# A change to a kernel

A Trainium2 kernel in raw Bass. Each change is traced through the code before it is run; then its result is given, and at the end why.

## The inputs

From the reference program:

~~~python
D_MODEL = 1024
BATCH = 1
SEQ = 256
DEPTH = 2
CTX_LEN = 256
GRID_W = 64
CHUNK = 128
BRANCH_W = 512
N_BRANCH = 3
N_HEADS_RWKV = 8
HEAD_DIM_RWKV = BRANCH_W // N_HEADS_RWKV
DECAY_LORA = 64
AAA_LORA = 64
MV_LORA = 32
GATE_LORA = 128
N_HEADS_RET = 4
HEAD_DIM_RET = BRANCH_W // N_HEADS_RET
N_HEADS_HGRN = 4
HEAD_DIM_HGRN = BRANCH_W // N_HEADS_HGRN
D_FF = 4 * D_MODEL
ROPE_BASE = 10000.0
NORM_EPS = 1e-6
RWKV_LN_EPS = 64e-5
L2_EPS = 1e-12
RWKV_SIZES = (BRANCH_W, BRANCH_W, BRANCH_W, DECAY_LORA, DECAY_LORA, AAA_LORA, AAA_LORA, GATE_LORA)
N_RWKV_IN = 3 * BRANCH_W + 2 * DECAY_LORA + 2 * AAA_LORA + GATE_LORA
N_RET_IN = 4 * BRANCH_W
N_HGRN_IN = 5 * BRANCH_W
N_GATE_IN = N_BRANCH * D_MODEL
N_IN = N_RWKV_IN + N_RET_IN + N_HGRN_IN + N_GATE_IN
kernel_name = 'hybrid_rwkv7_retnet_hgrn2_prefix_dit'
~~~

The reference program's inputs, by name, type and shape:

~~~text
x: float32 [1, 256, 1024]
c: float32 [1, 1024]
ctx: float32 [1, 256, 1024]
c_ctx: float32 [1024]
ada_w: float32 [2, 1024, 6144]
ada_b: float32 [2, 6144]
norm1_w: float32 [2, 1024]
norm2_w: float32 [2, 1024]
w_in: float32 [2, 1024, 9600]
rwkv_mu: float32 [2, 1920]
rwkv_w0: float32 [2, 2, 512]
rwkv_w_up: float32 [2, 2, 64, 512]
rwkv_a0: float32 [2, 2, 512]
rwkv_a_up: float32 [2, 2, 64, 512]
rwkv_g_up: float32 [2, 128, 512]
rwkv_k_k: float32 [2, 512]
rwkv_k_a: float32 [2, 512]
rwkv_r_k: float32 [2, 512]
rwkv_lnx_w: float32 [2, 512]
rwkv_lnx_b: float32 [2, 512]
rwkv_v0: float32 [1, 512]
rwkv_v_down: float32 [1, 1024, 32]
rwkv_v_up: float32 [1, 32, 512]
ret_decay: float32 [2, 2, 4]
hgrn_lb: float32 [2, 2, 512]
hgrn_norm_w: float32 [2, 512]
w_branch: float32 [2, 3, 512, 1024]
w_out: float32 [2, 1024, 1024]
mlp_w1: float32 [2, 1024, 4096]
mlp_w2: float32 [2, 4096, 1024]
final_norm_w: float32 [1024]
~~~

## The kernel

This version passes the check below. Parts that the changes do not touch are left out, as marked.

~~~python
import numpy as np
import concourse.bass as bass
import concourse.mybir as mybir
from contextlib import ExitStack
F32 = mybir.dt.float32
F32R = mybir.dt.float32r
U32 = mybir.dt.uint32
ALU = mybir.AluOpType
ACT = mybir.ActivationFunctionType
P = 128
D = 1024
KT = D // P
N = 512
NC = 256
L = 2
BW = 512
NT = BW // P
# ... lines 18 to 27 left out
K_ID, K_ONE, K_BONE, K_CENTRE = 0, 128, 256, 384
# ... lines 29 to 47 left out
Y = [0, 2048, 4096]
# ... lines 49 to 54 left out
RW_D = [4096, 11776]
RW_SCR, RW_KK, RW_SQ, RW_KS, RW_VT = 19456, 21504, 22016, 22528, 23040
# ... lines 57 to 62 stand in the diff
WORK = 29440
COND = RW_W + 1536
# ... lines 65 to 67 left out
ADA_AT = {
    ("start", 0): [(0, 0), (0, 1), (0, 2), (0, 3)],
    ("rk", 0, 0): [(0, 4)], ("rk", 0, 1): [(0, 5)], ("rk", 0, 2): [(0, 6)], ("rk", 0, 3): [(0, 7)],
    ("kk", 0, 0): [(0, 8)], ("values", 0, 0): [(0, 9)], ("level1", 0, 0): [(0, 10)], ("level3", 0, 0): [(0, 11)],
    ("kk", 0, 1): [(1, 0)], ("values", 0, 1): [(1, 1)], ("level1", 0, 1): [(1, 2)], ("level3", 0, 1): [(1, 3)],
    ("kk", 0, 2): [(1, 4)], ("values", 0, 2): [(1, 5)], ("level1", 0, 2): [(1, 6)], ("level3", 0, 2): [(1, 7)],
    ("kk", 0, 3): [(1, 8)], ("values", 0, 3): [(1, 9)], ("level1", 0, 3): [(1, 10)], ("level3", 0, 3): [(1, 11)],
# ... lines 75 to 107 left out
        self.sem, self.name, self.log, self.known, self.n = ctx.enter_context(nc.semaphore(name)), name, log, known, 0
    def step(self, key=None, by=1):
        self.n += by
        if key is not None:
            self.also(key)
        return by
# ... lines 114 to 116 left out
    def at(self, *key):
        if self.known is None:
            return 1
        name, n = self.known[key]
        assert name == self.name, (key, name, self.name)
        return n
class Banks:
    def __init__(self, psum, first, n, width, steps, known, loaded, held):
        self.psum, self.first, self.n, self.width, self.steps, self.known = psum, first, n, width, steps, known
        self.loaded, self.held, self.where, self.before = loaded, held, {}, []
        self.turn = 0
    def start_at(self, i):
        self.turn = i
# ... lines 130 to 133 left out
        self.before = sorted({self.held[i] for i in range(b, b + self.width) if i in self.held}, key=str)
# ... lines 135 to 139 left out
        drained = [self.known[("drained", *key)] for key in self.before]
        return [(self.steps[name].sem, n) for name, n in drained]
    def get(self, *key):
        b = self.first + self.where[key] * self.width
        return self.psum[:, 512 * b:512 * (b + self.width)]
def build_program(nc, known, wts, wsm, vec, con, rcon, xin, xscr, vscr, out):
    log = {}
    with ExitStack() as ctx:
# ... lines 148 to 156 left out
        vfirst = sb("v_first", [P, NT, N])
# ... lines 158 to 160 left out
        work = sb("work", [P, WORK])
        cond = work[:, COND:COND + CW * KT]
        psum = ctx.enter_context(nc.psum_tensor("psum", [P, 4096], F32))
        def same_place(of, name, shape, at=0):
# ... lines 165 to 178 left out
        big_filled, wide_filled = counter("big_filled"), counter("wide_filled")
# ... lines 180 to 186 left out
        vec_rwkv, act_rwkv, pool_rwkv = counter("vec_rwkv"), counter("act_rwkv"), counter("pool_rwkv")
        vec_hgrn, act_hgrn, pool_hgrn = counter("vec_hgrn"), counter("act_hgrn"), counter("pool_hgrn")
# ... lines 189 to 198 left out
        def banks(first, n, width=1):
            return Banks(psum, first, n, width, steps, known, loaded_vectors, held)
        big, first, second = banks(0, 4), banks(0, 1), banks(1, 1)
        wide, low_pair = banks(2, 1, 2), banks(0, 1, 2)
        mid = banks(4, 2)
        outb = banks(6, 2)
# ... lines 205 to 212 left out
        def wk(off, n=N):
            return work[:, off:off + n]
# ... lines 215 to 220 left out
        def pcol(l, name, i=0, n=1):
            o = l * NPL + COL[name] + i
            return par[:, o:o + n]
# ... lines 224 to 228 left out
        bones = kcol(K_BONE, P)
        eps = {"rms": kcol(K_EPS, 1), "ln": kcol(K_EPS + 1, 1), "l2": kcol(K_EPS + 2, 1)}
        segs = [(0, 0, NC), (1, NC, N)]
        def by_blocks(at, other, b, n, within=1):
# ... lines 233 to 257 left out
        def _(eng):
# ... lines 259 to 263 left out
            def split(*key):
                i, n = slot_at[key], split_at[key]
                eng.wait_ge(vec_split.sem, vec_split.at("weights split", n))
                return high[:, n % HIGHS, :], ring_r[:, i % RING, :]
# ... lines 268 to 274 left out
            def project(pool, filled, w, key, t0=0, tiles=range(KT)):
                if 0 in tiles:
                    pool.fill(*key)
                    for free in pool.freed():
                        eng.wait_ge(*free)
                ps = pool.get(*key)[:, 0:N - t0]
                for k in tiles:
                    last = rounded(ps, w, (normed_hi[:, k, t0:N], hT_r[:, k, t0:N]), k, k == 0, k == KT - 1)
                if KT - 1 in tiles:
                    last.then_inc(filled.sem, filled.step(key))
# ... lines 285 to 317 left out
            def sum_over(lhs, rhs, key, n=N):
                ps = big.fill(*key)
                for free in big.freed():
                    eng.wait_ge(*free)
                mm(ps[:, 0:n], lhs, rhs, start=True, stop=True).then_inc(big_filled.sem, big_filled.step(key))
# ... lines 323 to 371 left out
                eng.wait_ge(act_cond.sem, act_cond.at("drained", "ada rows", l_, g))
# ... lines 373 to 380 left out
            for l in range(L):
# ... lines 382 to 389 left out
                for what, c in ret_order:
# ... lines 391 to 418 left out
                        eng.wait_ge(vec_ret.sem, vec_ret.at("drained", "rA", l, c, 2))
                        eng.wait_ge(act_ret.sem, act_ret.at("drained", "rv tile", l, 3))
# ... lines 421 to 428 left out
                    if what == "N":
                        eng.wait_ge(pool_ret.sem, pool_ret.at("ret squared", l, c))
                        tile_sum(wk(RT_O + 512)[:, lo:N], ("rN", l, c), w)
                big.start_at(3 * l)
                for j in range(3 if l == 0 else 4):
                    project(big, big_filled, split("small", l, j), ("small", l, j), lo if j == 2 else 0)
# ... lines 435 to 437 left out
                def low_rank(c, d):
                    q = slice(64 * d, 64 * d + 64)
                    for j, n in enumerate(("zw", "za")):
                        ps = big.fill(n, l, c, d)
                        for free in big.freed():
                            eng.wait_ge(*free)
                        last = mm(ps, work[q, RW_W + 512 * j + P * c:RW_W + 512 * j + P * c + P],
                                  work[q, RW_SMALL + 512 * j:RW_SMALL + 512 * j + N], start=True, stop=True)
# ... lines 446 to 458 stand in the diff
                    if l > 0:
                        eng.wait_ge(act_rwkv.sem, act_rwkv.at("drained", "small", l, 3))
                        ps = first.fill("vgate", l, c)
                        for free in first.freed():
                            eng.wait_ge(*free)
                        last = mm(ps, wsm_up(work, wcol), work[0:32, RW_VD:RW_VD + N], start=True, stop=True)
                        last.then_inc(big_filled.sem, big_filled.step(("vgate", l, c)))
                    modulation("kk", l, c)
                    vsrc = (lambda q, m: vfirst[q, c, 64 * m:64 * m + 64]) if l == 0 else (
                        lambda q, m: work[q, RW_RKV + 1024 + 64 * m:RW_RKV + 1024 + 64 * m + 64])
# ... lines 469 to 472 left out
                    for d in range(2):
# ... lines 474 to 476 left out
                        eng.wait_ge(pool_rwkv.sem, pool_rwkv.at("b ready", l, c, d))
# ... lines 478 to 505 left out
                        eng.wait_ge(vec_rwkv.sem, vec_rwkv.at("drained", "gk", l, c, d))
                        eng.wait_ge(act_rwkv.sem, act_rwkv.at("drained", "vT", l, c))
# ... lines 508 to 522 left out
                            eng.wait_ge(act_rwkv.sem, act_rwkv.at("drained", "Z", l, c, d, j))
# ... lines 524 to 540 left out
                        eng.wait_ge(vec_rwkv.sem, vec_rwkv.at("drained", "dR", l, c, d, 5))
# ... lines 542 to 552 left out
                        eng.wait_ge(act_rwkv.sem, act_rwkv.at("drained", "uk", l, c, d))
# ... lines 554 to 583 left out
                    for i in range(M):
# ... lines 585 to 588 left out
                                eng.wait_ge(vec_rwkv.sem, vec_rwkv.at("drained", "pt", l, c, d))
                            if 0 < i < M - 1:
                                eng.wait_ge(vec_rwkv.sem, vec_rwkv.at("S", l, c, d, i))
                                last = added(mid.get("dS", l, c, d), d, m, m, cell(B + MT), lambda q, m: work[q, B + YK + 64 * i:B + YK + 64 * i + 64], False)
                                last.then_inc(mid_filled.sem, mid_filled.step(("dS", l, c, d, i)))
                        for d in range(2):
# ... lines 595 to 598 left out
                            ps = outb.get("O", l, c, d)
# ... lines 600 to 602 left out
                                eng.wait_ge(vec_rwkv.sem, vec_rwkv.at("S", l, c, d, i))
                            if i == max(m0, 1):
                                eng.wait_ge(vec_rwkv.sem, vec_rwkv.at("drained", "rr", l, c, d))
                            if i > 0:
# ... lines 607 to 614 stand in the diff
                    eng.wait_ge(vec_rwkv.sem, vec_rwkv.at("bonus terms", l, c))
# ... lines 616 to 623 stand in the diff
                    for free in mid.freed():
                        eng.wait_ge(*free)
# ... lines 626 to 631 left out
                def hlevel(h, j):
# ... lines 633 to 636 left out
                    if j < 7:
                        eng.wait_ge(act_hgrn.sem, act_hgrn.at("level keys", l, h, j))
# ... lines 639 to 660 left out
                    eng.wait_ge(act_hgrn.sem, act_hgrn.at("drained", "hl", l, h, 7))
                    eng.wait_ge(act_hgrn.sem, act_hgrn.at("drained", "hl", l, h, 8))
                    if h == 0:
                        eng.wait_ge(act_hgrn.sem, act_hgrn.at("drained", "hi tile", l, 3))
# ... lines 665 to 695 left out
                eng.wait_ge(act_hgrn.sem, act_hgrn.at("drained", "hf", l, 3, 3))
                for f in range(KT):
                    for b in range(3):
                        gate = split("ga", l, f, b)
# ... lines 700 to 769 left out
        def _(eng):
            tt, ts, stt, cp = (nc.vector.tensor_tensor, nc.vector.tensor_scalar, nc.vector.scalar_tensor_tensor,
# ... lines 772 to 781 left out
                        vec_hgrn.sem, vec_hgrn.step(("drained", "hd", l, h) if half else None))
# ... lines 783 to 811 left out
                eng.wait_ge(act_norm.sem, act_norm.at("rms", l, which))
# ... lines 813 to 884 left out
            def modulation_columns(l_, g):
                eng.wait_ge(out_filled.sem, out_filled.at("ada columns", l_, g))
                ps = side.get("ada columns", l_, g)[:, 0:32].rearrange("p (j i s) -> p i j s", j=4, s=2)
                bias = pcol(l_, "adab", 16 * g, 16).rearrange("p (i j s) -> p i j s", j=4, s=1).broadcast_to([P, 4, 4, 2])
                dst = mods[l_][:, 16 * g:16 * g + 16, :].rearrange("p (i j) s -> p i j s", j=4)
                tt(dst, ps, bias, ALU.add).then_inc(vec_cond.sem, vec_cond.step(("drained", "ada columns", l_, g)))
# ... lines 891 to 909 left out
            for l in range(L):
# ... lines 911 to 930 left out
                            eng.wait_ge(act_ret.sem, act_ret.at("drained", n, l, c))
# ... lines 932 to 975 left out
                                        wk(S + 128 - 128 * i, 256), ALU.mult).then_inc(vec_ret.sem, vec_ret.step(("drained", "rA", l, c, 2) if i else None))
# ... lines 977 to 985 left out
                        eng.wait_ge(act_ret.sem, act_ret.at("drained", "rg", l, c))
# ... lines 987 to 989 left out
                def mix(i, dst, key):
                    eng.wait_ge(act_rwkv.sem, act_rwkv.at("raw", l, i))
                    raw = RW_SCR
                    ctx = wants_context(l, i)
                    grid = wk(raw + 258, 396).rearrange("p (r t) -> p r t", t=66)
                    sides = wk(raw + 1166, NC)
                    tt(sides.rearrange("p (r t) -> p r t", t=GRID), grid[:, 1:5, 0:64], grid[:, 1:5, 2:66], ALU.add).then_inc(
                        vec_rwkv.sem, vec_rwkv.step())
                    eng.wait_ge(vec_rwkv.sem, vec_rwkv.n)
                    eng.wait_ge(act_rwkv.sem, act_rwkv.at("own part", l, i))
                    stt(dst[:, NC:N], sides, dcol(D_QMU + i), dst[:, NC:N], ALU.mult, ALU.add).then_inc(vec_rwkv.sem, vec_rwkv.step())
                    eng.wait_ge(vec_rwkv.sem, vec_rwkv.n)
                    eng.wait_ge(pool_rwkv.sem, pool_rwkv.at("neighbours", l, i))
                    if ctx:
                        stt(dst[:, 0:NC], wk(raw + 654, NC), dcol(D_HMU + i), dst[:, 0:NC], ALU.mult, ALU.add).then_inc(vec_rwkv.sem, vec_rwkv.step())
                        eng.wait_ge(vec_rwkv.sem, vec_rwkv.n)
                    stt(dst[:, NC:N], wk(raw + 654 + NC, NC), dcol(D_QMU + i), dst[:, NC:N], ALU.mult, ALU.add).then_inc(vec_rwkv.sem, vec_rwkv.step(key))
                    eng.wait_ge(vec_rwkv.sem, vec_rwkv.n)
# ... lines 1008 to 1018 left out
                def low_rank_parts(c):
                    for d in range(2):
# ... lines 1021 to 1024 left out
                        nc.vector.tensor_tensor_scan(G, msk, sg, 0.0, ALU.mult, ALU.add).then_inc(vec_rwkv.sem, vec_rwkv.step(("decay sums", l, c, d)))
                        eng.wait_ge(vec_rwkv.sem, vec_rwkv.n)
                    for d in range(2):
                        B = RW_D[d]
                        eng.wait_ge(act_rwkv.sem, act_rwkv.at("a sigmoid", l, c, d))
                        ts(wk(B + KTI), wk(B + BT), pcol(l, "ka", c), dcol(D_OMKA + c), ALU.mult, ALU.add).then_inc(vec_rwkv.sem, vec_rwkv.step())
                        eng.wait_ge(vec_rwkv.sem, vec_rwkv.n)
                def decayed(c):
                    tt(ks, wk(RW_D[0] + KTI)[:, lo:N], wk(RW_D[1] + KTI)[:, lo:N], ALU.add).then_inc(vec_rwkv.sem, vec_rwkv.step())
                    eng.wait_ge(vec_rwkv.sem, vec_rwkv.n)
                    for d in range(2):
                        B = RW_D[d]
                        eng.wait_ge(act_rwkv.sem, act_rwkv.at("decays", l, c, d))
                        tt(wk(B + BT), wk(B + BT), wk(B + ABT), ALU.mult).then_inc(vec_rwkv.sem, vec_rwkv.step())
# ... lines 1039 to 1052 stand in the diff
                        eng.wait_ge(vec_rwkv.sem, vec_rwkv.n)
                    weights_low(split_at["rw", l, c, 2] + 1)
                    mix(c, r, ("mixed", l, c))
                    eng.wait_ge(act_rwkv.sem, act_rwkv.at("kk rms", l, c))
                    tt(wk(RW_KK), wk(RW_KK), wk(RW_SQ), ALU.mult).then_inc(vec_rwkv.sem, vec_rwkv.step(("kk ready", l, c)))
                    eng.wait_ge(vec_rwkv.sem, vec_rwkv.n)
                    for d in range(2):
                        B = RW_D[d]
                        kk3, W3 = chunks(RW_KK), chunks(B + WW)
# ... lines 1062 to 1065 left out
                        tt(chunks(B + KR, 64, 64, 128, m0), chunks(RW_RKV, m0=m0), chunks(B + WW)[:, m0:, :], ALU.mult).then_inc(
                            vec_rwkv.sem, vec_rwkv.step(("prepared", l, c, d)))
                        eng.wait_ge(vec_rwkv.sem, vec_rwkv.n)
                    def values():
                        mix(8 + c, vv, ("mixed", l, 8 + c))
                        if l == 0:
# ... lines 1072 to 1084 stand in the diff
                        eng.wait_ge(mid_filled.sem, mid_filled.at("tb", l, c, d))
                        tt(chunks(B + BT), chunks(B + LT), over_chunks(kcol(K_LEV, 64), 64), ALU.mult).then_inc(vec_rwkv.sem, vec_rwkv.step(("level", l, c, d, 0)))
                        eng.wait_ge(vec_rwkv.sem, vec_rwkv.n)
                        tt(chunks(B + RR), ident64(kc), chunks(B + BT), ALU.subtract).then_inc(vec_rwkv.sem, vec_rwkv.step(("R first", l, c, d)))
                        eng.wait_ge(vec_rwkv.sem, vec_rwkv.n)
                        vec_rwkv.also(("T transposed", l, c, d, 0))
                        nc.vector.transpose(wk(B + TT), wk(B + RR)).then_inc(vec_rwkv.sem, vec_rwkv.step(("T", l, c, d, 0)))
                        eng.wait_ge(vec_rwkv.sem, vec_rwkv.n)
                    for d in range(2):
                        B = RW_D[d]
# ... lines 1095 to 1098 left out
                        tt(chunks(B + ABT, m0=m0), ps[:, m0:, 64:128], over_chunks(kcol(K_INCL + 64 * d, 64), 64, m0), ALU.mult).then_inc(vec_rwkv.sem, vec_rwkv.step(("drained", "gb", l, c, d)))
# ... lines 1100 to 1108 left out
                        tt(chunks(B + AKT, m0=m0), ps[:, m0:, 64:128], over_chunks(kcol(K_INCL + 64 * d, 64), 64, m0), ALU.mult).then_inc(vec_rwkv.sem, vec_rwkv.step(("drained", "gk", l, c, d)))
# ... lines 1110 to 1113 left out
                    for j in range(1, 6):
                        for d in range(2):
# ... lines 1116 to 1118 left out
                            tt(wk(B + o), wk(B + o), mid.get(n, l, c, d, j), ALU.subtract).then_inc(vec_rwkv.sem, vec_rwkv.step(("drained", n, l, c, d, j)))
                            eng.wait_ge(vec_rwkv.sem, vec_rwkv.n)
                            if j < 5:
                                vec_rwkv.also(("T", l, c, d, j))
                                nc.vector.transpose(wk(B + RR), wk(B + TT)).then_inc(vec_rwkv.sem, vec_rwkv.step(("T transposed", l, c, d, j)))
                                eng.wait_ge(vec_rwkv.sem, vec_rwkv.n)
                        if j == 2:
                            tt(ks, ks, k[:, lo:N], ALU.mult).then_inc(vec_rwkv.sem, vec_rwkv.step())
                            eng.wait_ge(vec_rwkv.sem, vec_rwkv.n)
                            stt(ks, ks, pcol(l, "rk", c), r[:, lo:N], ALU.mult, ALU.mult).then_inc(vec_rwkv.sem, vec_rwkv.step(("bonus terms", l, c)))
# ... lines 1129 to 1132 left out
                    for d in range(2):
                        B = RW_D[d]
                        eng.wait_ge(mid_filled.sem, mid_filled.at("pt", l, c, d))
                        tt(chunks(B + MT), ident64(kc), big.get("pt", l, c, d).rearrange("p (m t) -> p m t", t=64),
                                    ALU.add).then_inc(vec_rwkv.sem, vec_rwkv.step(("drained", "pt", l, c, d)))
                        eng.wait_ge(vec_rwkv.sem, vec_rwkv.n)
                    for i in range(M - 1):
                        for d in range(2):
# ... lines 1141 to 1144 left out
                            ts(wk(B + YK + 64 * (i + 1), 64), mid.get("dS", l, c, d)[:, 64 * m:64 * m + 64],
                                        work[:, B + WW + e:B + WW + e + 1], None, ALU.mult).then_inc(vec_rwkv.sem, vec_rwkv.step(("S", l, c, d, i + 1)))
# ... lines 1147 to 1149 left out
                        if i == 0:
                            for d in range(2):
                                B = RW_D[d]
                                eng.wait_ge(mid_filled.sem, mid_filled.at("rr", l, c, d))
                                tt(chunks(B + KR, 64, 64, 128, m0), chunks(B + KR, 64, 64, 128, m0),
# ... lines 1155 to 1180 stand in the diff
                    else:
                        weights_low(split_at["rw", l, c, 2] + 4)
                for what, h, i in hgrn_order():
                    if what == "P" and i == 1:
                        weights_low(split_at["hf" if h[0] < 4 else "hi", l, *(h if h[0] < 4 else h[1:])] + HIGHS)
                    if what == "P" and h[0] < 4 and h[1] == 2 and i == 1:
                        h = h[0]
                        eng.wait_ge(act_hgrn.sem, act_hgrn.at("hq silu", l, h))
                        for dd in range(2):
                            tt(wk(HG_Q_of(dd, h))[:, lo:N], wk(HG_T + 512 * (h % 2))[:, lo:N], wk(HG_F + 2048 * dd + 512 * h)[:, lo:N],
                               ALU.mult).then_inc(vec_hgrn.sem, vec_hgrn.step(("hq ready", l, h) if dd else None))
# ... lines 1192 to 1244 left out
                        eng.wait_ge(act_merge.sem, act_merge.at("drained", "ga", l, f, b))
# ... lines 1246 to 1278 left out
                            vec_mlp.sem, vec_mlp.step(("drained", "m1", l, f)))
# ... lines 1280 to 1297 left out
        def _(eng):
# ... lines 1299 to 1305 left out
            def rsqrt(done, dst, ps, scale, e, key, drained):
                act(dst, ps, ACT.Ln, bias=eps[e], scale=scale).then_inc(done.sem, done.step(drained))
                eng.wait_ge(done.sem, done.n)
                act(dst, dst, ACT.Exp, scale=-0.5).then_inc(done.sem, done.step(key))
                eng.wait_ge(done.sem, done.n)
# ... lines 1311 to 1334 left out
                        eng.wait_ge(vec_merge.sem, vec_merge.at("drained", "ot", l, k))
# ... lines 1336 to 1338 left out
                        eng.wait_ge(vec_mlp.sem, vec_mlp.at("drained", "m2", before, k))
# ... lines 1340 to 1375 left out
                    act_cond.sem, act_cond.step(("drained", "ada rows", l_, g)))
# ... lines 1377 to 1387 left out
            for l in range(L):
# ... lines 1389 to 1405 left out
                    act(wk(RT_V + 512 * i), dense.get("rv tile", l, i), ACT.Copy).then_inc(act_ret.sem, act_ret.step(("drained", "rv tile", l, i)))
# ... lines 1407 to 1420 left out
                                    act_ret.sem, act_ret.step(("drained", n, l, c) if to.start else None))
# ... lines 1422 to 1450 left out
                def raw(i, dst, ps, key):
                    if i != 12:
                        eng.wait_ge(vec_rwkv.sem, vec_rwkv.at("mixed", l, last_mixed[0]))
# ... lines 1454 to 1456 left out
                    if wants_context(l, i):
                        act(wk(RW_SCR + 1, NC), ps[:, 0:NC], ACT.Copy).then_inc(act_rwkv.sem, act_rwkv.step())
                        eng.wait_ge(act_rwkv.sem, act_rwkv.n)
                    act(grid, latent, ACT.Copy).then_inc(act_rwkv.sem, act_rwkv.step(("raw", l, i)))
# ... lines 1461 to 1467 left out
                eng.wait_ge(pool_rwkv.sem, pool_rwkv.at("pads rwkv", l, -1))
                for j in range(3):
                    eng.wait_ge(big_filled.sem, big_filled.at("small", l, j))
                    raw(12 + j, wk(RW_SMALL + 512 * j), big.get("small", l, j), ("drained", "small", l, j))
                    weights_high(min(split_at["small", l, j] + HIGHS, split_at["rw", l, 0, 2]) + 1)
                if l > 0:
                    eng.wait_ge(big_filled.sem, big_filled.at("small", l, 3))
                    act(work[0:32, RW_VD:RW_VD + N], big.get("small", l, 3)[0:32, :], ACT.Copy).then_inc(act_rwkv.sem, act_rwkv.step(("drained", "small", l, 3)))
                    eng.wait_ge(act_rwkv.sem, act_rwkv.n)
                    weights_high(min(split_at["small", l, 3] + HIGHS, split_at["rw", l, 0, 2]) + 1)
                eng.wait_ge(vec_rwkv.sem, vec_rwkv.at("mixed", l, 12))
                act(wk(RW_SMALL), wk(RW_SMALL), ACT.Tanh).then_inc(act_rwkv.sem, act_rwkv.step())
                eng.wait_ge(act_rwkv.sem, act_rwkv.n)
                eng.wait_ge(vec_rwkv.sem, vec_rwkv.at("mixed", l, 14))
                act(wk(RW_SMALL + 1024)[:, lo:N], wk(RW_SMALL + 1024)[:, lo:N], ACT.Sigmoid).then_inc(act_rwkv.sem, act_rwkv.step(("small ready", l)))
                eng.wait_ge(act_rwkv.sem, act_rwkv.n)
                for c in range(NT):
                    def low_rank(c, d):
                        B = RW_D[d]
                        eng.wait_ge(big_filled.sem, big_filled.at("zw", l, c, d))
                        act(wk(B + WW), big.get("zw", l, c, d), ACT.Sigmoid, bias=pcol(l, "w0", 4 * d + c)).then_inc(act_rwkv.sem, act_rwkv.step(("drained", "zw", l, c, d)))
                        eng.wait_ge(act_rwkv.sem, act_rwkv.n)
                        act_rwkv.also(("decay sigmoid", l, c, d))
                        eng.wait_ge(big_filled.sem, big_filled.at("za", l, c, d))
# ... lines 1492 to 1498 stand in the diff
                    def decays(c):
                        for d in range(2):
                            B = RW_D[d]
                            eng.wait_ge(vec_rwkv.sem, vec_rwkv.at("decay sums", l, c, d))
                            act(wk(B + WW), wk(B + LT), ACT.Exp, scale=-DECAY).then_inc(act_rwkv.sem, act_rwkv.step())
# ... lines 1504 to 1518 stand in the diff
                    for d in range(2):
# ... lines 1520 to 1533 stand in the diff
                            eng.wait_ge(mid_filled.sem, mid_filled.at(n, l, c, d))
                            act(dst, mid.get(n, l, c, d).rearrange("p (m t) -> p m t", t=64), ACT.Copy).then_inc(act_rwkv.sem, act_rwkv.step(("drained", n, l, c, d)))
# ... lines 1536 to 1539 left out
                    for d in range(2):
                        B = RW_D[d]
                        eng.wait_ge(mid_filled.sem, mid_filled.at("mv", l, c, d))
                        act(chunks(B + YK, 64, 0, 128), mid.get("mv", l, c, d).rearrange("p (m t) -> p m t", t=64),
                                     ACT.Copy).then_inc(act_rwkv.sem, act_rwkv.step(("drained", "mv", l, c, d)))
                        eng.wait_ge(act_rwkv.sem, act_rwkv.n)
                    for j in range(1, 6):
                        for d in range(2):
                            B = RW_D[d]
# ... lines 1549 to 1553 left out
                        if j > 3:
                            weights_high(split_at["rw", l, c, 2] + j - 2)
                    for d in range(2):
                        B = RW_D[d]
                        eng.wait_ge(wide_filled.sem, wide_filled.at("uk", l, c, d))
# ... lines 1559 to 1571 stand in the diff
                    else:
                        tables(SIGMOID)
                eng.wait_ge(vec_rwkv.sem, vec_rwkv.at("drained", "O", l, 3, 1))
                if l == 0:
                    eng.dma_start(vscr, vfirst[:, :, :]).then_inc(v_saved.sem, v_saved.step(("v first saved",), 16))
                for what, h, i in hgrn_order():
# ... lines 1578 to 1582 left out
                                act(wk(HG_V + 512 * i), dense.get("hi tile", l, i), ACT.Copy).then_inc(act_hgrn.sem, act_hgrn.step(("drained", "hi tile", l, i)))
                                eng.wait_ge(act_hgrn.sem, act_hgrn.n)
                    elif what == "P" and i == 1:
# ... lines 1586 to 1588 left out
                        if dd < 2:
                            F, K = wk(HG_F + 2048 * dd + 512 * h), wk(HG_K + 2048 * dd + 512 * h)
                            om, low = dcol(D_OML + 8 * l + 4 * dd + h), dcol(D_LOW + 8 * l + 4 * dd + h)
                            act(F, ps, ACT.Sigmoid).then_inc(act_hgrn.sem, act_hgrn.step())
                            eng.wait_ge(act_hgrn.sem, act_hgrn.n)
                            act(K, ps, ACT.Sigmoid, scale=-1.0).then_inc(act_hgrn.sem, act_hgrn.step(("drained", "hf", l, h, dd)))
                            eng.wait_ge(act_hgrn.sem, act_hgrn.n)
                            act(F, F, ACT.Identity, bias=low, scale=om).then_inc(act_hgrn.sem, act_hgrn.step(("forget", l, h, dd)))
                            eng.wait_ge(act_hgrn.sem, act_hgrn.n)
                            act(K, K, ACT.Copy, scale=om).then_inc(act_hgrn.sem, act_hgrn.step(("keys", l, h, dd)))
# ... lines 1599 to 1604 left out
                            act(wk(HG_T + 512 * (h % 2))[:, lo:N], ps[:, 0:w], ACT.Silu).then_inc(act_hgrn.sem, act_hgrn.step(("drained", "hf", l, h, 2)))
# ... lines 1606 to 1608 left out
                            act(wk(Y[YH] + 512 * h)[:, lo:N], ps[:, 0:w], ACT.Silu).then_inc(act_hgrn.sem, act_hgrn.step(("drained", "hf", l, h, 3)))
# ... lines 1610 to 1623 left out
                                eng.wait_ge(vec_rwkv.sem, vec_rwkv.at("drained", "gate", l, 3))
# ... lines 1625 to 1705 left out
        def _(eng):
            tt = nc.gpsimd.tensor_tensor
            eng.wait_ge(loaded_constants.sem, loaded_constants.at("constants"))
            for l in range(L):
                lo, w, m0 = first_query(l)
                for what, c in ret_order:
                    if what == "O":
# ... lines 1713 to 1715 left out
                        tt(wk(RT_O + 512)[:, lo:N], wk(RT_O)[:, lo:N], wk(RT_O)[:, lo:N], ALU.mult).then_inc(pool_ret.sem, pool_ret.step(("ret squared", l, c)))
                        eng.wait_ge(pool_ret.sem, pool_ret.n)
                def pads(c):
                    nc.gpsimd.memset(wk(RW_SCR, 654), 0.0).then_inc(pool_rwkv.sem, pool_rwkv.step(("pads rwkv", l, c)))
                    eng.wait_ge(pool_rwkv.sem, pool_rwkv.n)
                def neighbours(i):
                    eng.wait_ge(act_rwkv.sem, act_rwkv.at("raw", l, i))
                    S = RW_SCR + 654
                    if wants_context(l, i):
                        tt(wk(S, NC), wk(RW_SCR, NC), wk(RW_SCR + 2, NC), ALU.add).then_inc(pool_rwkv.sem, pool_rwkv.step())
                        eng.wait_ge(pool_rwkv.sem, pool_rwkv.n)
                    grid = wk(RW_SCR + 258, 396).rearrange("p (r t) -> p r t", t=66)
                    s3 = wk(S + NC, NC).rearrange("p (r t) -> p r t", t=GRID)
                    tt(s3, grid[:, 0:4, 1:65], grid[:, 2:6, 1:65], ALU.add).then_inc(pool_rwkv.sem, pool_rwkv.step(("neighbours", l, i)))
                    eng.wait_ge(pool_rwkv.sem, pool_rwkv.n)
                eng.wait_ge(vec_ret.sem, vec_ret.at("ret y", l, 3))
                eng.wait_ge(loaded_masks.sem, loaded_masks.at("masks"))
                pads(-1)
                for j in range(3):
# ... lines 1735 to 1743 stand in the diff
                        B = RW_D[d]
                        tt(wk(B + BT), wk(B + BT), wk(RW_KK), ALU.mult).then_inc(pool_rwkv.sem, pool_rwkv.step(("b ready", l, c, d)))
                        eng.wait_ge(pool_rwkv.sem, pool_rwkv.n)
                    neighbours(8 + c)
                    for j in range(1, 6):
                        for d in range(2):
                            B = RW_D[d]
# ... lines 1751 to 1753 left out
                            elif j == 2:
                                eng.wait_ge(vec_rwkv.sem, vec_rwkv.at("R first", l, c, d))
                            else:
                                eng.wait_ge(mid_filled.sem, mid_filled.at("Z", l, c, d, j - 2))
# ... lines 1758 to 1769 stand in the diff
                    eng.wait_ge(pool_hgrn.sem, pool_hgrn.n)
                for what, h, i in hgrn_order():
                    if what == "S" and i < 8:
# ... lines 1773 to 1775 left out
                        if j < 7:
                            eng.wait_ge(act_hgrn.sem, act_hgrn.at("level keys", l, h, j))
# ... lines 1778 to 1791 left out
                def branch_high(b, k):
                    nc.gpsimd.tensor_copy(y_hi[:, b, k, t0:t1], wk(Y[b] + 512 * k)[:, t0:t1]).then_inc(
                        pool_mlp.sem, pool_mlp.step(("branch high", l, b, k)))
                    eng.wait_ge(pool_mlp.sem, pool_mlp.n)
                for h in range(4):
# ... lines 1797 to 1800 left out
                    tt(wk(HG_T + 512 + 512 * (h % 2))[:, lo:N], wk(o)[:, lo:N], wk(o)[:, lo:N], ALU.mult).then_inc(pool_hgrn.sem, pool_hgrn.step(("hgrn squared", l, h)))
# ... lines 1802 to 1880 left out
def lay_out(inp):
# ... lines 1882 to 1885 left out
    rw = np.cumsum([0, BW, BW, BW, 128, 128, 128])
# ... lines 1887 to 1967 left out
~~~

## The check

Each version is built for the chip and then run in the instruction-level simulator with its race detector on. The run must end, and the outputs must be finite and agree with the reference within bounds. A version can fail by a data race, a semaphore race, a deadlock, NaN or inf, wrong values, a read of memory that it has not written, or a refusal by the build. The simulator fills memory that was never written with NaN and refuses most reads of bytes that still belong to an earlier tile. The race detector takes semaphore waits and drains, with what follows from them, as order. Queue order serves between TensorE's matmuls and transposes, except in the row-tile case below; on another engine it does not order a compute instruction's write after an earlier compute instruction's read, whatever the distance. It also counts as data races, when nothing orders them, two engines on one PSUM bank and 32-partition quadrant, reads included; two matmuls from different row tiles of one tiling mode into one bank and quadrant; and two Pool instructions in which different Q7 cores both read or both write the same 16 partitions, the cores being counted from each operand's start partition. A wait on an engine's compute instruction covers its earlier compute instructions. Most reads of SBUF or PSUM bytes last written under another tensor's name are refused, padding included.

## Change 1, to the kernel above

~~~diff
--- before.py
+++ after.py
@@ -57,6 +57,9 @@
 RW_RKV, RW_SMALL, RW_W, RW_VD = 23552, 25088, 26624, 28928
 (KR, BT, KTI, LT, TT, ABT, MT, AKT, RR, YK, BTT, KTT, WW) = (
     0, 1024, 1536, 2048, 2560, 3072, 3584, 4096, 4608, 5120, 6144, 6656, 7168)
+T_OUT, T_SQ, T_RMS, T_BONUS = (
+    [a] * 3 + [RW_SCR + 512 * i] for i, a in enumerate((RW_D[0] + RR, RW_D[0] + TT, RW_D[1] + RR, RW_D[1] + TT)))
+T_VGATE, T_VDIFF = RW_D[1] + TT, RW_D[1] + RR
 HG_F, HG_Q, HG_K, HG_A, HG_V, HG_T = 6144, 10240, 14336, 18432, 24576, 26624
 GATE_HI, MG_HI, MG, Y_HI, MG_T = 6144, 10240, 14336, 18432, 24576
 HID_HI, HID_LO, NORMED_HI, HID_T = 0, 10240, 14336, 18432
@@ -446,13 +449,13 @@
                         last.then_inc(big_filled.sem, big_filled.step((n, l, c, d)))
                 for c in range(NT):
                     wcol = slice(P * c, P * c + P)
-                    project(big, big_filled, split("rw", l, c, 1), ("rkv", l, c, 1))
                     if c == 0:
+                        project(big, big_filled, split("rw", l, c, 1), ("rkv", l, c, 1))
                         eng.wait_ge(act_rwkv.sem, act_rwkv.at("small ready", l))
                         for d in range(2):
                             low_rank(c, d)
                     project(big, big_filled, split("rw", l, c, 0), ("rkv", l, c, 0), lo)
-                    eng.wait_ge(pool_rwkv.sem, pool_rwkv.at("kk squared", l, c))
+                    eng.wait_ge(act_rwkv.sem, act_rwkv.at("kk squared", l, c))
                     big.start_at(2)
                     sum_over(bones, wk(RW_SQ), ("kk norm", l, c))
                     project(second, big_filled, split("rw", l, c, 2), ("rkv", l, c, 2))
@@ -607,8 +610,9 @@
                                 last = added(ps, d, m, m, lambda q, m: work[q, B + YK + 64 * i:B + YK + 64 * i + 64], cell(B + KR, 128, 64), False)
                             if i == M - 1:
                                 last.then_inc(out_filled.sem, out_filled.step(("O", l, c, d)))
-                    big.start_at(0)
+                    big.start_at(0 if c == NT - 1 else 3)
                     if c < NT - 1:
+                        project(big, big_filled, split("rw", l, c + 1, 1), ("rkv", l, c + 1, 1))
                         low_rank(c + 1, 0)
                     if c < NT - 1:
                         low_rank(c + 1, 1)
@@ -616,8 +620,8 @@
                     sum_over(bones, wk(RW_KS)[:, lo:N], ("bonus", l, c), w)
                     sum_over(work[:, RW_W + 1024 + P * c:RW_W + 1024 + P * c + P], wk(RW_SMALL + 1024)[:, lo:N],
                              ("gate", l, c), w)
-                    eng.wait_ge(pool_rwkv.sem, pool_rwkv.at("centred squared", l, c))
-                    sum_over(bones, wk(RW_SCR + 512)[:, lo:N], ("var", l, c), w)
+                    eng.wait_ge(act_rwkv.sem, act_rwkv.at("centred squared", l, c))
+                    sum_over(bones, wk(T_SQ[c])[:, lo:N], ("var", l, c), w)
                 def hdiag(h):
                     eng.wait_ge(vec_hgrn.sem, vec_hgrn.at("hq ready", l, h))
                     ps = mid.fill("hd", l, h)
@@ -1039,14 +1043,17 @@
                         eng.wait_ge(vec_rwkv.sem, vec_rwkv.n)
                         tt(wk(B + KTI), wk(B + KTI), wk(B + ABT), ALU.mult).then_inc(vec_rwkv.sem, vec_rwkv.step())
                         eng.wait_ge(vec_rwkv.sem, vec_rwkv.n)
+                def keys(c):
+                    k = wk(RW_RKV + 512)
+                    mix(4 + c, k, ("mixed", l, 4 + c))
+                    ts(wk(RW_KK), k, pcol(l, "kk", c), None, ALU.mult).then_inc(vec_rwkv.sem, vec_rwkv.step(("kk raw", l, c)))
+                    eng.wait_ge(vec_rwkv.sem, vec_rwkv.n)
+                keys(0)
                 low_rank_parts(0)
                 decayed(0)
                 for c in range(NT):
                     r, k = wk(RW_RKV), wk(RW_RKV + 512)
                     vv = vfirst[:, c, :] if l == 0 else wk(RW_RKV + 1024)
-                    mix(4 + c, k, ("mixed", l, 4 + c))
-                    ts(wk(RW_KK), k, pcol(l, "kk", c), None, ALU.mult).then_inc(vec_rwkv.sem, vec_rwkv.step(("kk raw", l, c)))
-                    eng.wait_ge(vec_rwkv.sem, vec_rwkv.n)
                     for d in range(2):
                         B = RW_D[d]
                         tt(wk(B + KTI), wk(B + KTI), k, ALU.mult).then_inc(vec_rwkv.sem, vec_rwkv.step())
@@ -1072,13 +1079,13 @@
                             vec_rwkv.also(("v ready", l, c))
                             return
                         eng.wait_ge(v_back.sem, v_back.at("v first back"))
-                        tt(wk(RW_SCR + 512), vfirst[:, c, :], vv, ALU.subtract).then_inc(vec_rwkv.sem, vec_rwkv.step())
+                        tt(wk(T_VDIFF), vfirst[:, c, :], vv, ALU.subtract).then_inc(vec_rwkv.sem, vec_rwkv.step())
                         eng.wait_ge(vec_rwkv.sem, vec_rwkv.n)
                     def values_gated():
                         eng.wait_ge(act_rwkv.sem, act_rwkv.at("vgate sigmoid", l, c))
-                        tt(wk(RW_SCR + 512), wk(RW_SCR + 512), wk(RW_SCR), ALU.mult).then_inc(vec_rwkv.sem, vec_rwkv.step())
+                        tt(wk(T_VDIFF), wk(T_VDIFF), wk(T_VGATE), ALU.mult).then_inc(vec_rwkv.sem, vec_rwkv.step())
                         eng.wait_ge(vec_rwkv.sem, vec_rwkv.n)
-                        tt(vv, vv, wk(RW_SCR + 512), ALU.add).then_inc(vec_rwkv.sem, vec_rwkv.step(("v ready", l, c)))
+                        tt(vv, vv, wk(T_VDIFF), ALU.add).then_inc(vec_rwkv.sem, vec_rwkv.step(("v ready", l, c)))
                         eng.wait_ge(vec_rwkv.sem, vec_rwkv.n)
                     def first_level(d):
                         B = RW_D[d]
@@ -1155,26 +1162,27 @@
                                             big.get("rr", l, c, d).rearrange("p (m t) -> p m t", t=64)[:, m0:, :], ALU.add).then_inc(vec_rwkv.sem, vec_rwkv.step(("drained", "rr", l, c, d)))
                                 eng.wait_ge(vec_rwkv.sem, vec_rwkv.n)
                     eng.wait_ge(out_filled.sem, out_filled.at("O", l, c, 0))
-                    cp(wk(RW_SCR)[:, lo:N], outb.get("O", l, c, 0)[:, lo:N]).then_inc(vec_rwkv.sem, vec_rwkv.step(("drained", "O", l, c, 0)))
+                    cp(wk(T_OUT[c])[:, lo:N], outb.get("O", l, c, 0)[:, lo:N]).then_inc(vec_rwkv.sem, vec_rwkv.step(("drained", "O", l, c, 0)))
                     eng.wait_ge(vec_rwkv.sem, vec_rwkv.n)
                     eng.wait_ge(out_filled.sem, out_filled.at("O", l, c, 1))
-                    tt(wk(RW_SCR)[:, lo:N], wk(RW_SCR)[:, lo:N], outb.get("O", l, c, 1)[:, lo:N], ALU.add).then_inc(vec_rwkv.sem, vec_rwkv.step(("drained", "O", l, c, 1)))
+                    tt(wk(T_OUT[c])[:, lo:N], wk(T_OUT[c])[:, lo:N], outb.get("O", l, c, 1)[:, lo:N], ALU.add).then_inc(vec_rwkv.sem, vec_rwkv.step(("drained", "O", l, c, 1)))
                     eng.wait_ge(vec_rwkv.sem, vec_rwkv.n)
                     vec_rwkv.also(("centred", l, c))
                     if c < NT - 1:
+                        keys(c + 1)
                         low_rank_parts(c + 1)
                     eng.wait_ge(big_filled.sem, big_filled.at("bonus", l, c))
-                    tt(wk(RW_SCR + 1536)[:, lo:N], big.get("bonus", l, c)[:, 0:w], vv[:, lo:N], ALU.mult).then_inc(vec_rwkv.sem, vec_rwkv.step(("drained", "bonus", l, c)))
+                    tt(wk(T_BONUS[c])[:, lo:N], big.get("bonus", l, c)[:, 0:w], vv[:, lo:N], ALU.mult).then_inc(vec_rwkv.sem, vec_rwkv.step(("drained", "bonus", l, c)))
                     eng.wait_ge(vec_rwkv.sem, vec_rwkv.n)
                     eng.wait_ge(act_rwkv.sem, act_rwkv.at("rwkv rms", l, c))
-                    tt(wk(RW_SCR)[:, lo:N], wk(RW_SCR)[:, lo:N], wk(RW_SCR + 1024)[:, lo:N], ALU.mult).then_inc(vec_rwkv.sem, vec_rwkv.step())
+                    tt(wk(T_OUT[c])[:, lo:N], wk(T_OUT[c])[:, lo:N], wk(T_RMS[c])[:, lo:N], ALU.mult).then_inc(vec_rwkv.sem, vec_rwkv.step())
                     eng.wait_ge(vec_rwkv.sem, vec_rwkv.n)
-                    ts(wk(RW_SCR)[:, lo:N], wk(RW_SCR)[:, lo:N], pcol(l, "lnw", c), pcol(l, "lnb", c), ALU.mult, ALU.add).then_inc(vec_rwkv.sem, vec_rwkv.step())
+                    ts(wk(T_OUT[c])[:, lo:N], wk(T_OUT[c])[:, lo:N], pcol(l, "lnw", c), pcol(l, "lnb", c), ALU.mult, ALU.add).then_inc(vec_rwkv.sem, vec_rwkv.step())
                     eng.wait_ge(vec_rwkv.sem, vec_rwkv.n)
-                    tt(wk(RW_SCR)[:, lo:N], wk(RW_SCR)[:, lo:N], wk(RW_SCR + 1536)[:, lo:N], ALU.add).then_inc(vec_rwkv.sem, vec_rwkv.step())
+                    tt(wk(T_OUT[c])[:, lo:N], wk(T_OUT[c])[:, lo:N], wk(T_BONUS[c])[:, lo:N], ALU.add).then_inc(vec_rwkv.sem, vec_rwkv.step())
                     eng.wait_ge(vec_rwkv.sem, vec_rwkv.n)
                     eng.wait_ge(big_filled.sem, big_filled.at("gate", l, c))
-                    tt(wk(Y[0] + 512 * c)[:, lo:N], wk(RW_SCR)[:, lo:N], big.get("gate", l, c)[:, 0:w], ALU.mult).then_inc(vec_rwkv.sem, vec_rwkv.step(("drained", "gate", l, c)))
+                    tt(wk(Y[0] + 512 * c)[:, lo:N], wk(T_OUT[c])[:, lo:N], big.get("gate", l, c)[:, 0:w], ALU.mult).then_inc(vec_rwkv.sem, vec_rwkv.step(("drained", "gate", l, c)))
                     eng.wait_ge(vec_rwkv.sem, vec_rwkv.n)
                     if c < NT - 1:
                         decayed(c + 1)
@@ -1492,7 +1500,7 @@
                         act(wk(B + BT), big.get("za", l, c, d), ACT.Sigmoid, bias=pcol(l, "a0", 4 * d + c)).then_inc(act_rwkv.sem, act_rwkv.step(("drained", "za", l, c, d)))
                         eng.wait_ge(act_rwkv.sem, act_rwkv.n)
                         act_rwkv.also(("a sigmoid", l, c, d))
-                    def project(j):
+                    def project(c, j):
                         eng.wait_ge(big_filled.sem, big_filled.at("rkv", l, c, j))
                         dst = vfirst[:, c, :] if j == 2 and l == 0 else wk(RW_RKV + 512 * j)
                         raw(4 * j + c, dst, (second if j == 2 else big).get("rkv", l, c, j), ("drained", "rkv", l, c, j))
@@ -1504,15 +1512,18 @@
                             eng.wait_ge(act_rwkv.sem, act_rwkv.n)
                             act(wk(B + ABT), wk(B + LT), ACT.Exp, scale=DECAY).then_inc(act_rwkv.sem, act_rwkv.step(("decays", l, c, d)))
                             eng.wait_ge(act_rwkv.sem, act_rwkv.n)
-                    if c > 0:
-                        eng.wait_ge(pool_rwkv.sem, pool_rwkv.at("pads rwkv", l, c - 1))
-                    project(1)
+                    def keys_squared(c):
+                        eng.wait_ge(vec_rwkv.sem, vec_rwkv.at("kk raw", l, c))
+                        act(wk(RW_SQ), wk(RW_KK), ACT.Square).then_inc(act_rwkv.sem, act_rwkv.step(("kk squared", l, c)))
+                        eng.wait_ge(act_rwkv.sem, act_rwkv.n)
                     if c == 0:
+                        project(0, 1)
                         low_rank(c, 0)
                         low_rank(c, 1)
+                        keys_squared(0)
                         tables(LOG_EXP)
                         decays(c)
-                    project(0)
+                    project(c, 0)
                     eng.wait_ge(big_filled.sem, big_filled.at("kk norm", l, c))
                     rsqrt(act_rwkv, wk(RW_SQ), big.get("kk norm", l, c), 1.0, "l2", ("kk rms", l, c), ("drained", "kk norm", l, c))
                     eng.wait_ge(vec_rwkv.sem, vec_rwkv.at("kk ready", l, c))
@@ -1520,14 +1531,14 @@
                         e = 0 if d == 0 else 63
                         act(chunks(RW_D[d] + KR, 1, e, 128), chunks(RW_KK, 1, e), ACT.Copy).then_inc(act_rwkv.sem, act_rwkv.step(("edges", l, c, d)))
                         eng.wait_ge(act_rwkv.sem, act_rwkv.n)
-                    project(2)
+                    project(c, 2)
                     for d in range(2):
                         B = RW_D[d]
                         for n, dst in (("tkk", chunks(B + YK, 64, 64, 128)), ("tb", chunks(B + BTT)), ("tk", chunks(B + KTT))):
                             if l > 0 and d == 1 and n == "tkk":
                                 eng.wait_ge(vec_rwkv.sem, vec_rwkv.at("mixed", l, 8 + c))
                                 eng.wait_ge(big_filled.sem, big_filled.at("vgate", l, c))
-                                act(wk(RW_SCR), first.get("vgate", l, c), ACT.Sigmoid, bias=pcol(l, "v0", c)).then_inc(act_rwkv.sem, act_rwkv.step(("drained", "vgate", l, c)))
+                                act(wk(T_VGATE), first.get("vgate", l, c), ACT.Sigmoid, bias=pcol(l, "v0", c)).then_inc(act_rwkv.sem, act_rwkv.step(("drained", "vgate", l, c)))
                                 tables(LOG_EXP)
                                 eng.wait_ge(act_rwkv.sem, act_rwkv.n)
                                 act_rwkv.also(("vgate sigmoid", l, c))
@@ -1559,13 +1570,18 @@
                         act(wk(B + LT, 1024), (wide, low_pair)[d].get("uk", l, c, d), ACT.Copy, scale=-1.0).then_inc(act_rwkv.sem, act_rwkv.step(("drained", "uk", l, c, d)))
                         eng.wait_ge(act_rwkv.sem, act_rwkv.n)
                     weights_high(split_at["rw", l, c, 2] + 4)
+                    eng.wait_ge(vec_rwkv.sem, vec_rwkv.at("centred", l, c))
+                    act(wk(T_SQ[c])[:, lo:N], wk(T_OUT[c])[:, lo:N], ACT.Square).then_inc(act_rwkv.sem, act_rwkv.step(("centred squared", l, c)))
+                    eng.wait_ge(act_rwkv.sem, act_rwkv.n)
                     if c < NT - 1:
                         tables(SIGMOID)
+                        project(c + 1, 1)
                         low_rank(c + 1, 0)
                         low_rank(c + 1, 1)
+                        keys_squared(c + 1)
                         tables(LOG_EXP)
                     eng.wait_ge(big_filled.sem, big_filled.at("var", l, c))
-                    rsqrt(act_rwkv, wk(RW_SCR + 1024)[:, lo:N], big.get("var", l, c)[:, 0:w], 1.0 / 64, "ln", ("rwkv rms", l, c),
+                    rsqrt(act_rwkv, wk(T_RMS[c])[:, lo:N], big.get("var", l, c)[:, 0:w], 1.0 / 64, "ln", ("rwkv rms", l, c),
                           ("drained", "var", l, c))
                     if c < NT - 1:
                         decays(c + 1)
@@ -1735,9 +1751,6 @@
                     neighbours(12 + j)
                 for c in range(NT):
                     neighbours(4 + c)
-                    eng.wait_ge(vec_rwkv.sem, vec_rwkv.at("kk raw", l, c))
-                    tt(wk(RW_SQ), wk(RW_KK), wk(RW_KK), ALU.mult).then_inc(pool_rwkv.sem, pool_rwkv.step(("kk squared", l, c)))
-                    eng.wait_ge(pool_rwkv.sem, pool_rwkv.n)
                     neighbours(c)
                     eng.wait_ge(vec_rwkv.sem, vec_rwkv.at("kk ready", l, c))
                     for d in range(2):
@@ -1758,12 +1771,6 @@
                             tt(chunks(B + (KTI if j % 2 else BT)), chunks(B + LT),
                                         over_chunks(kcol(K_LEV + 64 * j, 64), 64), ALU.mult).then_inc(pool_rwkv.sem, pool_rwkv.step(("level", l, c, d, j)))
                             eng.wait_ge(pool_rwkv.sem, pool_rwkv.n)
-                    eng.wait_ge(vec_rwkv.sem, vec_rwkv.at("centred", l, c))
-                    tt(wk(RW_SCR + 512)[:, lo:N], wk(RW_SCR)[:, lo:N], wk(RW_SCR)[:, lo:N], ALU.mult).then_inc(pool_rwkv.sem, pool_rwkv.step(("centred squared", l, c)))
-                    eng.wait_ge(pool_rwkv.sem, pool_rwkv.n)
-                    if c < NT - 1:
-                        eng.wait_ge(vec_rwkv.sem, vec_rwkv.at("drained", "gate", l, c))
-                        pads(c)
                 eng.wait_ge(vec_rwkv.sem, vec_rwkv.at("drained", "gate", l, 3))
                 for h in range(4):
                     nc.gpsimd.memset(wk(HG_A + 1536 * h, 1536), 0.0).then_inc(pool_hgrn.sem, pool_hgrn.step(("scores clear", l, h)))
~~~

### Trace

1. Diff, hunk by hunk.
- Constants: T_OUT = [8704]*3+[19456], T_SQ = [6656]*3+[19968], T_RMS = [16384]*3+[20480], T_BONUS = [14336]*3+[20992]; T_VGATE = 14336, T_VDIFF = 16384.
- TensorE: the key projection of c+1 moves into the tail of c; "kk squared" and "centred squared" are waited on `act_rwkv`; `big.start_at` is 3 for c<3.
- VectorE: `keys(c)` runs once before the loop, then in each tail after "centred"; the scratch tiles are renamed.
- ScalarE: `project(c, j)`, `keys_squared`, the centred Square; project(c+1, 1) in the tail; the wait on pads(c-1) goes.
- Pool: both squares and the per-chunk `pads(c)` go.

2. Do the new tiles overlap live fields? With B=4096, TT is 6656..7168 and RR is 8704..9216. With B=11776 they are 14336..14848 and 16384..16896. Each is 512 wide, and the neighbours (LT ends at 2560, ABT begins at 3072, AKT ends at 4608, YK begins at 5120) stay clear. The fields are disjoint.

3. Is TT/RR idle when T_OUT is written? The `cp` follows `out_filled.at("O", l, c, 0)`; TensorE completes in program order, so its earlier reads of D[0]+RR are over. VectorE's own transposes there precede it with waits. Pool's printed level work touches BT, KTI and LT only. T_SQ is written after `vec_rwkv.at("centred", l, c)`, which follows "O" d=1. T_RMS is written after "var", and T_BONUS after "bonus", both later. That closes for c=0, 1, 2.

4. c=3 uses RW_SCR. The last mix of the layer (i=11) is finished on VectorE before T_OUT[3] is written, and Pool's neighbour reads precede that mix. HGRN tiles start at 6144 and ScalarE enters them after "O", 3, 1, so D fields would be unsafe at c=3; the list's fourth entry avoids them. HG_A clears 18432 onward after "drained gate" 3.

5. Removed pads: does staging stay zero-bordered? `raw` writes 1..256 and a latent `grid` inside the first 654 columns; `neighbours` writes from 654, and `sides` sits at 1166..1421. The vgate, vdiff, output, square, rms and bonus tiles formerly in RW_SCR now lie in D for c<3. So pads(-1) survives until T_OUT[3], after the layer's last mix. The next layer pads again.
The removed wait on pads also carried "drained gate". `raw` still waits `vec_rwkv.at("mixed", l, last_mixed[0])`, the previous staging consumer: i=8+c before i=4+c+1.

6. k overwritten early? ScalarE's project(c+1, 1) writes RW_RKV+512 after the centred wait. VectorE's last read of the old k is `tt(ks, ks, k...)` at j == 2, well before "centred". At l=1, vv sits at RW_RKV+1024 and is read by the bonus multiply; project(c+1, 2) follows the "kk ready" of c+1, later on VectorE. No clash.

7. RW_KK and RW_SQ. VectorE rewrites RW_KK in keys(c+1) after act "raw" and pool "neighbours" of i=4+c+1; those cover ScalarE's "edges" read and Pool's "b ready" read. ScalarE writes RW_SQ after "kk raw"; the old TensorE read ended before ScalarE's earlier "kk norm" wait, and the old VectorE read precedes "kk raw". Square reads RW_KK before VectorE's in-place multiply, which waits "kk rms", later on ScalarE.

8. Banks in `big`, tail c<3: rkv1 in 3, zw0 0, za0 1, zw1 2, za1 3, bonus 0, gate 1, var 2. Next chunk: rkv0 in 3, then `big.start_at(2)` puts kk norm in 2, second is 1, vgate is 0. At c=3: bonus 0, gate 1, var 2, as before. At c=0: l=0 smalls in 0..2, rkv1 3, four low-rank tiles in 0..3, rkv0 0. Each fill takes `freed` waits on "drained" keys. za1 in bank 3 waits "drained rkv", which ScalarE issues before its low_rank. The shared turn is reset at kk norm, so pt and rr see the old state.

9. Deadlock in the tail, c=0. TensorE: O, rkv1(1), low rank, bonus, gate, var. VectorE: centred, then keys(1), which needs ScalarE raw and Pool neighbours(5). ScalarE: Square needs centred only, raw needs rkv1 filled, low_rank needs zw/za, keys_squared needs "kk raw". Pool reaches neighbours(5) directly after its levels. VectorE next needs decay sigmoids, which ScalarE gives before keys_squared; bonus then waits for zw0 drained, var for zw1 drained. ScalarE then takes var, VectorE takes rms. c=1 and c=2 repeat this; c=3 skips the early part. At the start, keys(0) precedes low_rank_parts(0), and keys_squared(0) precedes decays(0): acyclic.

10. Are the weights for rkv1(c+1) split in time? ScalarE runs `weights_high(split_at["rw", l, c, 2] + 4)` before the centred wait. VectorE's call for that split is in lines left out. The old code also mixed 4+c+1 at the top of c+1 ahead of any printed weights_low there, and the printed tail for c<3 has no such call. So the low split is most plausibly ahead of the tail, in the elided level section; its exact place is not printed.

11. Layer 1 vgate: ScalarE writes D[1]+TT after "mixed" 8+c, which is after VectorE's last T_BONUS read. VectorE multiplies after "vgate sigmoid". `first_level(1)` later fills D[1]+RR and D[1]+TT. Does values_gated run before it? The calls are in lines left out; nothing printed contradicts that order. VectorE's own T_RMS read precedes the vdiff write.

12. Square(T_OUT) versus VectorE's in-place T_OUT multiply: that waits "rwkv rms", after Square on ScalarE. TensorE's T_SQ read ends before rms; first_level(0) of c+1 comes after that on VectorE. With lo=256 at l=1, every T_SQ write and read is `[:, lo:N]`, so no unwritten half is read.

13. Legality: ScalarE Square SBUF to SBUF in fp32 is ordinary. All moved counter keys are stepped on `act_rwkv` and awaited on `act_rwkv`, so the name assert holds; no stale `pool_rwkv` wait on "kk squared", "centred squared" or pads(c) remains in the printed code.

14. Weighing. No printed line yields a race, cycle or stale read. The riskiest new access is vgate/vdiff in D[1]+TT and RR, closed against the previous chunk by the "mixed" wait but dependent on the elided call order; the early project comes next. Forecast: it is expected to pass.

Verdict before the run: it passes the check (chance of passing: 80 in 100).

### Result

The version passed the check. It also gave the right result on a Trainium2 chip.

## Why change 1 passed

A near version failed with a data race:

~~~text
RaceCondition: Single-core race (core 0)
WRITE(work) without proper synchronization with prior op READ(work) which is DVE instruction #534, but this WRITE is only synchronized with DVE instructions through #531.
Prior Instruction I-18344 : DVE TensorTensor wait:S[vec_rwkv]>=362 out=[dt.float32@work_set+8704:[[29440, 128], [1, 512]]] in=[dt.float32@work_set+8704:[[29440, 128], [1, 512]], dt.float32@work_set+14336:[[29440, 128], [1, 512]]] op=AluOpType.add  update:S[vec_rwkv]++1
[cut]
~~~

From that version to this one (the hunks that bear on the fault; 4 others are left out):

~~~diff
--- before.py
+++ after.py
@@ -58,5 +58,6 @@
 (KR, BT, KTI, LT, TT, ABT, MT, AKT, RR, YK, BTT, KTT, WW) = (
     0, 1024, 1536, 2048, 2560, 3072, 3584, 4096, 4608, 5120, 6144, 6656, 7168)
-T_OUT, T_SQ, T_RMS, T_BONUS = RW_D[0] + RR, RW_D[0] + TT, RW_D[1] + RR, RW_D[1] + TT
+T_OUT, T_SQ, T_RMS, T_BONUS = (
+    [a] * 3 + [RW_SCR + 512 * i] for i, a in enumerate((RW_D[0] + RR, RW_D[0] + TT, RW_D[1] + RR, RW_D[1] + TT)))
 T_VGATE, T_VDIFF = RW_D[1] + TT, RW_D[1] + RR
 HG_F, HG_Q, HG_K, HG_A, HG_V, HG_T = 6144, 10240, 14336, 18432, 24576, 26624
@@ -1172,15 +1173,15 @@
                         low_rank_parts(c + 1)
                     eng.wait_ge(big_filled.sem, big_filled.at("bonus", l, c))
-                    tt(wk(T_BONUS)[:, lo:N], big.get("bonus", l, c)[:, 0:w], vv[:, lo:N], ALU.mult).then_inc(vec_rwkv.sem, vec_rwkv.step(("drained", "bonus", l, c)))
+                    tt(wk(T_BONUS[c])[:, lo:N], big.get("bonus", l, c)[:, 0:w], vv[:, lo:N], ALU.mult).then_inc(vec_rwkv.sem, vec_rwkv.step(("drained", "bonus", l, c)))
                     eng.wait_ge(vec_rwkv.sem, vec_rwkv.n)
                     eng.wait_ge(act_rwkv.sem, act_rwkv.at("rwkv rms", l, c))
-                    tt(wk(T_OUT)[:, lo:N], wk(T_OUT)[:, lo:N], wk(T_RMS)[:, lo:N], ALU.mult).then_inc(vec_rwkv.sem, vec_rwkv.step())
+                    tt(wk(T_OUT[c])[:, lo:N], wk(T_OUT[c])[:, lo:N], wk(T_RMS[c])[:, lo:N], ALU.mult).then_inc(vec_rwkv.sem, vec_rwkv.step())
                     eng.wait_ge(vec_rwkv.sem, vec_rwkv.n)
-                    ts(wk(T_OUT)[:, lo:N], wk(T_OUT)[:, lo:N], pcol(l, "lnw", c), pcol(l, "lnb", c), ALU.mult, ALU.add).then_inc(vec_rwkv.sem, vec_rwkv.step())
+                    ts(wk(T_OUT[c])[:, lo:N], wk(T_OUT[c])[:, lo:N], pcol(l, "lnw", c), pcol(l, "lnb", c), ALU.mult, ALU.add).then_inc(vec_rwkv.sem, vec_rwkv.step())
                     eng.wait_ge(vec_rwkv.sem, vec_rwkv.n)
-                    tt(wk(T_OUT)[:, lo:N], wk(T_OUT)[:, lo:N], wk(T_BONUS)[:, lo:N], ALU.add).then_inc(vec_rwkv.sem, vec_rwkv.step())
+                    tt(wk(T_OUT[c])[:, lo:N], wk(T_OUT[c])[:, lo:N], wk(T_BONUS[c])[:, lo:N], ALU.add).then_inc(vec_rwkv.sem, vec_rwkv.step())
                     eng.wait_ge(vec_rwkv.sem, vec_rwkv.n)
                     eng.wait_ge(big_filled.sem, big_filled.at("gate", l, c))
-                    tt(wk(Y[0] + 512 * c)[:, lo:N], wk(T_OUT)[:, lo:N], big.get("gate", l, c)[:, 0:w], ALU.mult).then_inc(vec_rwkv.sem, vec_rwkv.step(("drained", "gate", l, c)))
+                    tt(wk(Y[0] + 512 * c)[:, lo:N], wk(T_OUT[c])[:, lo:N], big.get("gate", l, c)[:, 0:w], ALU.mult).then_inc(vec_rwkv.sem, vec_rwkv.step(("drained", "gate", l, c)))
                     eng.wait_ge(vec_rwkv.sem, vec_rwkv.n)
                     if c < NT - 1:
~~~

The easiest place to break is the last chunk, c = 3. ScalarE passes `eng.wait_ge(vec_rwkv.sem, vec_rwkv.at("drained", "O", l, 3, 1))` and goes on to HGRN while VectorE is still finishing the RWKV output. HGRN's `HG_F` starts at 6144 and `HG_K` at 14336, over the `RW_D` fields.

The list keeps this right: `[a] * 3 + [RW_SCR + 512 * i]` puts the c = 3 tiles at 19456 to 21504. HGRN's printed ScalarE targets miss that span. Pool clears it as part of `HG_A`, but only after `vec_rwkv.at("drained", "gate", l, 3)`. Chunks 0 to 2 may use `RW_D`, since HGRN has not begun.

The near version used 8704, 6656, 16384 and 14336 for every chunk. Its message names the VectorE add reading 8704 and 14336, which is the add of `T_BONUS` into `T_OUT`, DVE #534; the writer was ordered only through #531. The writer is cut off. Likely it is ScalarE's HGRN forget or key activation: `HG_K` with dd = 0, h = 0 is exactly 14336, and `HG_F` with dd = 1, h = 1 is 8704.

The deciding rule is in the check and the message: a write must be ordered by a wait after an earlier read on another engine.

The trace in hindsight. Step 4 decided it: it saw that ScalarE enters HGRN after "O", 3, 1 and that the list's fourth entry avoids those fields. Step 2 is false in "LT ends at 2560": `act(wk(B + LT, 1024)` runs to 3072 and covers TT. This is harmless, because that "uk" write and TensorE's use of it come before the "O" or "centred" waits. Steps 8, 10 and 11 lean on left-out lines (the bank turn and fill, the weights_low placement, the call order of values_gated); step 12's lo = 256 is not printed either. The pass settles, for the simulator and the chip run, that step 10's early key projection and step 11's vgate tiles did not fail. The other recounted addresses and banks agree.

To carry over. When scratch tiles move into fields that a later phase reuses, check the last loop trip separately: find the wait that lets the next phase's writer start, and see whether it covers the last read of those tiles.
